# A change to a kernel

A Trainium2 kernel in raw Bass. Each change is traced through the code before it is run; then its result is given, and at the end why.

## The inputs

From the reference program:

~~~python
D_MODEL = 1024
BATCH = 1
SEQ = 512
DEPTH = 1
D_MIX = D_MODEL
GLA_HEADS = 4
GLA_DV = D_MIX // 2 // GLA_HEADS
GLA_DK = GLA_DV // 2
GLA_LOWRANK = 16
GLA_TAU = 16.0
GLA_CHUNK = 64
SWA_HEADS = 8
SWA_KV_HEADS = 2
SWA_HD = (D_MIX - GLA_HEADS * GLA_DV) // SWA_HEADS
SWA_WINDOW = 128
D_FF = 2816
CONV_K = 3
EPS = 1e-6
GLA_Q = GLA_HEADS * GLA_DK
GLA_K = GLA_HEADS * GLA_DK
GLA_V = GLA_HEADS * GLA_DV
GLA_R = GLA_HEADS * GLA_DV
SWA_Q = SWA_HEADS * SWA_HD
SWA_K = SWA_KV_HEADS * SWA_HD
SWA_V = SWA_KV_HEADS * SWA_HD
SPLITS = (GLA_Q, GLA_K, GLA_V, GLA_R, GLA_LOWRANK, SWA_Q, SWA_K, SWA_V)
P_IN = sum(SPLITS)
DEPTH_2 = 2
CHUNK = 64
Q_BLOCK = 128
N_A_LAYERS = DEPTH_2 // 2
N_B_LAYERS = DEPTH_2 - N_A_LAYERS
CONV_WIDTH = 31
D_FF_2 = 4 * D_MODEL
N_HEADS = 8
QK_NOPE_DIM = 128
QK_ROPE_DIM = 64
QK_HEAD_DIM = QK_NOPE_DIM + QK_ROPE_DIM
V_HEAD_DIM = 128
Q_LORA_RANK = 384
KV_LORA_RANK = 256
ROPE_BASE = 10000.0
RMS_EPS = 1e-6
LN_EPS = 1e-5
def setup_inputs(seed=0):
    out = dict(first_inputs(seed))
    for name, value in second_inputs(seed + 1).items():
        if name != "x":
            out[name + "_2"] = value
    return out
def setup_inputs(seed=0):
    import zlib
    import numpy as np
    out = dict(_drawn_inputs(seed))
    spreads = {}
    factors = {'mix_norm': 3.714,
     'b_alpha': 4.248,
     'gla_norm': 7.533,
     'q_norm': 8.0,
     'k_norm': 8.0,
     'sinks': 46.592,
     'ffn_norm': 5.154,
     'conv_b': 4.861,
     'conv_b_pw1_2': 22.92,
     'mla_q_norm_g_2': 14.218,
     'mix_pre_g_2': 4.415,
     'mix_post_g_2': 6.663,
     'ffn_pre_g_2': 5.66,
     'ffn_post_g_2': 6.447,
     'conv_b_dw_2': 8.0,
     'conv_ln_g_2': 7.412,
     'conv_ln_b_2': 8.0,
     'conv_b_pw2_2': 8.0,
     'kv_in_g_2': 4.255,
     'kv_norm_g_2': 5.19}
    for name, (base, spread) in spreads.items():
        noise = np.random.default_rng([zlib.crc32(name.encode()), seed]).standard_normal(out[name].shape)
        drawn = base * np.exp(spread * noise) if base else spread * noise
        out[name] = __import__('jax').numpy.asarray(drawn.astype(out[name].dtype))
    for name, factor in factors.items():
        out[name] = (out[name] * factor).astype(out[name].dtype)
    return out
~~~

## The kernel

This version passes the check below. Parts that the changes do not touch are left out, as marked.

~~~python
from contextlib import ExitStack
import numpy as np
import concourse.bass as bass
from concourse import mybir
F32 = mybir.dt.float32
F32R = mybir.dt.float32r
I32 = mybir.dt.int32
ALU = mybir.AluOpType
ACT = mybir.ActivationFunctionType
AX_X = mybir.AxisListType.X
P = 128
SEQ = 512
D = 1024
KD = D // P
UNIT = 1024
RING = 4
AHEAD = 3
EPS = 1e-6
LN_EPS = 1e-5
NEG = -1e30
GLA_H, GLA_DK, GLA_DV, GLA_RANK, CHUNK = 4, 64, 128, 16, 64
SWA_H, SWA_KV, SWA_HD, WINDOW = 8, 2, 64, 128
D_FF = 2816
UP_PAIRS = D_FF // P
PAIRS_A = 12
# ... lines 26 to 31 stand in the diff
NCH = SEQ // CHUNK
USE_LOOPS = True
PRODUCTS = [
# ... lines 35 to 41 stand in the diff
]
UNIT0, TILE0 = {}, {}
_u = _t = 0
for _name, _units, _tiles in PRODUCTS:
    UNIT0[_name], TILE0[_name] = _u, _t
    _u, _t = _u + _units, _t + _tiles
N_UNITS = _u
SPLITS = [
    ("mix", 8), ("attn", 8), ("ffn", 8), ("prodA", PAIRS_A), ("prodB", PAIRS_B), ("pre0", 8), ("conv", 8),
# ... lines 51 to 53 left out
SPLIT0 = {}
_x = 0
for _name, _n in SPLITS:
    SPLIT0[_name] = _x
# ... lines 58 to 87 left out
def program(nc, xT, stream, vectors, w_alpha, consts, consts1, consts2, outT, stage=99):
    ctx = ExitStack()
    with ctx:
        def sb(name, shape, dtype=F32, where=ctx):
            return where.enter_context(nc.sbuf_tensor(name, shape, dtype))
        def sem(name):
            return ctx.enter_context(nc.semaphore(name))
# ... lines 95 to 97 left out
        w_hi = [sb(f"w_hi{i}", [P, UNIT], F32R) for i in range(RING)]
        w_lo = [sb(f"w_lo{i}", [P, UNIT], F32R) for i in range(RING)]
# ... lines 100 to 102 left out
        TW = SEQ + 8
        tmp = [sb(f"tmp{i}", [P, TW]) for i in range(6)]
        ssum = sb("ssum", [P, SEQ])
        r_pre = sb("r_pre", [P, SEQ])
# ... lines 107 to 112 left out
        a_hi = sb("a_hi", [P, KD * SEQ], F32R, at_a)
        a_lo = sb("a_lo", [P, KD * SEQ], F32R, at_a)
# ... lines 115 to 125 left out
        big = ExitStack()
# ... lines 127 to 137 left out
        z_v = sb("z_v", [P, NB * SEQ], where=big)
        z_sk = sb("z_sk", [P, P + SEQ], where=big)
        z_vs = sb("z_vs", [P, NB * P], where=big)
        z_lr = sb("z_lr", [P, SEQ], where=big)
        w_al = sb("w_al", [P, 256], where=big)
        big.close()
        z_r = m[:, 0:4 * SEQ]
        gla_a23 = m[:, 4 * SEQ:6 * SEQ]
        big = ExitStack()
        g_hi = sb("g_hi", [P, 16 * SEQ], F32R, big)
        g_lo = sb("g_lo", [P, 16 * SEQ], F32R, big)
        big.close()
        big = ExitStack()
# ... lines 151 to 156 stand in the diff
        v_tok = sb("v_tok", [P, NB * MLA_H * V_DIM], where=big)
        small_mla = ExitStack()
        b_hi = sb("b_hi", [P, KD * SEQ], F32R, small_mla)
        b_lo = sb("b_lo", [P, KD * SEQ], F32R, small_mla)
        small_mla.close()
        small_mla = ExitStack()
# ... lines 163 to 165 left out
        big.close()
# ... lines 167 to 172 left out
        bank = [ctx.enter_context(nc.psum_tensor(f"bank{i}", [P, SEQ], F32)) for i in range(8)]
# ... lines 174 to 179 left out
        unit_used = sem("unit_used")
        out_read = sem("out_read")
        xhi_ready = sem("xhi_ready")
# ... lines 183 to 188 left out
        def T(t, k, w=SEQ):
            return t[:, k * w:(k + 1) * w]
        def col(name, k=0):
            c = COL0[name] + k
            return cols[:, c:c + 1]
        def col_at(name, k):
            return cols[:, bass.ds(COL0[name] + k, 1)]
        def f(x):
            return x.bitcast(F32)
# ... lines 198 to 234 left out
        p_zero = sem("p_zero")
# ... lines 236 to 255 left out
        swa_pv = sem("swa_pv")
        taps_a = sem("taps_a")
        taps_b = sem("taps_b")
        tap_mid = sem("tap_mid")
        tap_one = sem("tap_one")
        gated = sem("gated")
# ... lines 262 to 268 stand in the diff
        ln_silu = sem("ln_silu")
        h_ready = sem("h_ready")
        hid_sq = sem("hid_sq")
        rope_sw = sem("rope_sw")
        rope_t = sem("rope_t")
        rope_done = sem("rope_done")
        mla_sc = sem("mla_sc")
        mla_mx = sem("mla_mx")
        mla_exp = sem("mla_exp")
        mla_pn = sem("mla_pn")
        mla_tr = sem("mla_tr")
        mla_ev = sem("mla_ev")
        mla_ea = sem("mla_ea")
# ... lines 282 to 287 stand in the diff
            return j if j < 6 else j + 3
        block = ctx.enter_context(nc.Block())
        @block.sync
        def _(sp):
            def load(n, slot):
                if not isinstance(n, int) or n >= RING:
                    sp.wait_ge(wlo_ready, n - RING + 1)
                src = stream[bass.ds(n * P, P), :] if not isinstance(n, int) else stream[n * P:(n + 1) * P, :]
                sp.dma_start(w_raw[slot][:, :], src).then_inc(w_landed[slot], 16)
# ... lines 297 to 321 left out
        def _(pool):
            def add_squares(name):
                for k in range(1, STAT_TILES[name] - 1):
# ... lines 325 to 327 left out
                    pool.tensor_tensor(ssum[:, :], ssum[:, :], sq_buf[(k - 1) % 2], ALU.add).then_inc(sum_added, 1)
            def gate_products(name, pairs):
                base = 0 if name == "prodA" else PAIRS_A
                def body(i):
                    for j in range(2):
                        pool.wait_ge(gated, 2 * i + (base + j + 1))
                        pool.wait_ge(taps_b, 2 * i + (base + j + 1))
# ... lines 335 to 337 left out
            def hidden_squares(half):
                def body(i):
                    for j in range(4):
                        pool.wait_ge(out_read, 4 * i + (TILE0[f"ff1{half[1]}{half[0]}"] + j + 1))
                        pool.wait_ge(x_ready, 4 * i + (SPLIT0[f"hid{half}"] + j - 1))
                        pool.tensor_tensor(tmp[2 + j % 2][:, 0:SEQ], tmp[j % 2][:, 0:SEQ], tmp[j % 2][:, 0:SEQ],
                                           ALU.mult).then_inc(hid_sq, 1)
                looped(pool, 4, body)
            pool.memset(z_sk[:, 0:P], 0.0).then_inc(p_zero, 1)
# ... lines 347 to 356 left out
            pool.wait_ge(unit_used, UNIT0["wout"])
            pool.memset(gla_a[:, :], 0.0).then_inc(p_zero, 1)
            pool.memset(gla_a23, 0.0).then_inc(p_zero, 1)
# ... lines 360 to 362 left out
            for i in range(2):
                pool.memset(tmp[i][:, 0:2], 0.0).then_inc(p_zero, 1)
            gate_products("prodA", PAIRS_A)
            gate_products("prodB", PAIRS_B)
            add_squares("pre0")
            if stage < 4:
                return
# ... lines 370 to 377 stand in the diff
                else:
                    pool.wait_ge(mean_add, k)
                    pool.tensor_tensor(ssum[:, :], ssum[:, :], T(cv, k), ALU.add).then_inc(mean_add, 1)
            add_squares("ln_var")
            add_squares("post0")
            add_squares("ffpre0")
# ... lines 384 to 398 left out
        def _(act):
            def w_hi_of(n, slot):
                if isinstance(n, int) and n >= N_UNITS:
                    return
                rounds = (n - slot) // RING + 1 if isinstance(n, int) else None
                assert rounds is not None
                act.wait_ge(w_landed[slot], 16 * rounds)
                if n >= RING:
                    act.wait_ge(unit_used, n - RING + 1)
                act.activation(w_hi[slot][:, :], w_raw[slot][:, :], ACT.Copy).then_inc(whi_ready, 1)
            def w_hi_loop(n0, i, j):
# ... lines 410 to 414 left out
                act.wait_ge(unit_used, 4 * i + (n - RING + 1))
                act.activation(w_hi[slot][:, :], w_raw[slot][:, :], ACT.Copy).then_inc(whi_ready, 1)
            def square(name, k, src, n=D):
# ... lines 418 to 425 left out
                act.activation(dst, src, ACT.Square, scale=float(n) ** -0.5).then_inc(sq_ready, 1)
            def load_sqrt(no):
                act.activation(small[:, 64 + no:65 + no], small[:, 60:61], ACT.Sqrt)
            def take_root(name, dst, eps=EPS):
                c = 4 * STAT_NO[name]
                act.wait_ge(stat_done, STAT_NO[name] + 1)
                act.activation(rms[:, c:c + NB], bank[4][:, 0:NB], ACT.Sqrt,
                               bias=small[:, 60:61] if eps == EPS else small[:, 61:62]).then_inc(rms_ready, 1)
                act.wait_ge(spread_done, STAT_NO[name] + 1)
                act.activation(dst[:, :], bank[4][:, :], ACT.Copy).then_inc(r_ready, 1)
            def x_hi(dst, k, src, gain):
                act.activation(T(dst, k), src, ACT.Identity, scale=gain).then_inc(xhi_ready, 1)
# ... lines 438 to 447 left out
            for n in range(z0, z0 + 6):
                w_hi_of(n + AHEAD, (n + AHEAD) % RING)
                if n < z0 + 5:
                    src = T(z_sq, n) if n < 4 else z_sk[:, P:]
# ... lines 452 to 456 left out
                    act.activation(swa_sq_buf(n), src, ACT.Square, scale=SWA_HD ** -0.5).then_inc(swa_sq, 1)
# ... lines 458 to 500 left out
            act.activation(gla_e[:, :], gla_e[:, :], ACT.Exp, scale=-1.0).then_inc(a_chain, 1)
            act.wait_ge(a_chain, 2)
            act.activation(gla_e[:, :], gla_e[:, :], ACT.Ln, bias=1.0).then_inc(gla_l, 1)
            act.wait_ge(gla_cum, 2)
            act.activation(gla_e[:, :], gla_b[:, :], ACT.Exp, scale=1.0 / 16).then_inc(gla_exp, 1)
            act.activation(gla_ke[:, :], gla_b[:, :], ACT.Exp, scale=-1.0 / 16).then_inc(gla_exp, 1)
            act.wait_ge(gla_cum, 3)
            act.activation(gla_kd[:, :], gla_kd[:, :], ACT.Exp, scale=1.0 / 16).then_inc(gla_exp, 1)
            last = gla_b[:, :].rearrange("p (t n c) -> p t n c", t=2, c=CHUNK)[:, :, :, CHUNK - 1]
            act.activation(small[:, 8:8 + 2 * NCH].rearrange("p (t n) -> p t n", t=2), last, ACT.Exp,
                           scale=1.0 / 16).then_inc(gla_exp, 1)
            act.wait_ge(gla_pe, 8)
            act.activation(T(gla_kdt, 1), bank[6][:, :], ACT.Copy).then_inc(gla_exp, 1)
            for t in range(4):
                act.activation(T(z_r, t), T(z_r, t), ACT.Silu).then_inc(silu_r, 1)
            load_sqrt(len(STATS) + 1)
            for hd in range(GLA_H):
                act.wait_ge(gla_pe, 13 + hd)
                act.activation(gla_sq_buf(hd), bank[hd][:, :], ACT.Square, scale=GLA_DV ** -0.5).then_inc(gla_sq, 1)
# ... lines 520 to 522 left out
            for hd in range(GLA_H):
# ... lines 524 to 526 left out
                act.activation(T(og_hi, hd), tmp[hd][:, 0:SEQ], ACT.Copy).then_inc(xhi_ready, 1)
            for k in range(8):
                w_hi_of(UNIT0["wout"] + k + AHEAD, (UNIT0["wout"] + k + AHEAD) % RING)
                act.wait_ge(out_read, TILE0["wout"] + k + 1)
# ... lines 531 to 538 left out
            def up(name, split, first_pair, pairs):
                n0, x0 = UNIT0[name], SPLIT0[split]
                def body(i):
                    for j in range(2):
                        pr = first_pair + j + 1
                        w_hi_loop(n0, i, 2 * j)
                        act.wait_ge(out_read, 4 * i + (TILE0[name] + 2 * j + 1))
                        act.activation(tmp[2][:, 0:SEQ], tmp[0][:, 2:2 + SEQ], ACT.Identity,
                                       scale=conv_col(i, first_pair + j, 0, 2), bias=conv_col(i, first_pair + j, 0, 3))\
                            .then_inc(tap_mid, 1)
                        w_hi_loop(n0, i, 2 * j + 1)
                        act.wait_ge(out_read, 4 * i + (TILE0[name] + 2 * j + 2))
                        act.activation(tmp[3][:, 0:SEQ], tmp[1][:, 2:2 + SEQ], ACT.Identity,
                                       scale=conv_col(i, first_pair + j, 1, 2), bias=conv_col(i, first_pair + j, 1, 3))\
# ... lines 553 to 555 left out
                        act.activation(tmp[4][:, 0:SEQ], tmp[2][:, 0:SEQ], ACT.Silu).then_inc(gated, 1)
                        act.wait_ge(prod, 2 * i + pr)
                        act.activation(at(g_hi, 2 * i + j), tmp[4][:, 0:SEQ], ACT.Copy).then_inc(xhi_ready, 1)
# ... lines 559 to 562 left out
            act.wait_ge(p_zero, 5)
            act.wait_ge(r_ready, STAT_NO["ffn"] + 1)
            up("upA", "prodA", 0, PAIRS_A)
            for n in range(UNIT0["downA"], UNIT0["upB"]):
                w_hi_of(n + AHEAD, (n + AHEAD) % RING)
            up("upB", "prodB", PAIRS_A, PAIRS_B)
            for k in range(KD):
                if k % 4 == 0:
                    first = UNIT0["downB"] + k // 4 * (PAIRS_B // 2)
                    for n in range(first, first + PAIRS_B // 2):
                        w_hi_of(n + AHEAD, (n + AHEAD) % RING)
                act.wait_ge(out_read, TILE0["downB"] + k + 1)
                x_hi(a_hi, k, T(h, k), col("pre", k))
                if k == 7:
                    load_sqrt(STAT_NO["pre0"])
                square("pre0", k, T(h, k))
# ... lines 579 to 591 stand in the diff
                act.wait_ge(cen_ready, k + 1)
                square("ln_var", k, T(cv, k))
# ... lines 594 to 602 stand in the diff
                        n = UNIT0[product] + per_tile_units * k + u + AHEAD
                        w_hi_of(n, n % RING)
                    act.wait_ge(out_read, TILE0[product] + k + 1)
                    if k == 7:
                        load_sqrt(STAT_NO[stat])
                    square(stat, k, T(m, k))
                take_root(stat, r_post)
            def next_operand(h0, gain, g0, stat):
                for k in range(KD):
                    act.wait_ge(h_ready, h0 + k + 1)
                    x_hi(a_hi, k, T(h, k), col(gain, g0 + k))
# ... lines 614 to 619 left out
            def feed_forward(layer):
                for half in range(2):
# ... lines 622 to 624 left out
                    def body(i):
                        for j in range(4):
                            w_hi_loop(n0, i, j)
                            act.wait_ge(out_read, 4 * i + (t0 + j + 1))
                            act.activation(at(g_hi, 4 * i + j), tmp[j % 2][:, 0:SEQ], ACT.Square)\
                                .then_inc(xhi_ready, 1)
# ... lines 631 to 646 left out
            for k in range(2):
                act.wait_ge(out_read, TILE0["dkv"] + k + 1)
                square("ckv", k, T(c_kv, k), KV_RANK)
            act.wait_ge(unit_used, UNIT0["dq"])
            for k in range(2):
                x_hi(a_hi, k, T(c_kv, k), col("ckv_norm", k))
            for k in range(3):
                act.wait_ge(out_read, TILE0["dq"] + k + 1)
# ... lines 655 to 660 left out
            for i in range(MLA_H):
# ... lines 662 to 674 left out
                act.activation(probT[:, SEQ:2 * SEQ], bank[6][:, :], ACT.Copy).then_inc(mla_ea, 1)
                act.wait_ge(mla_pv, i + 1)
                act.activation(T(a_hi, i), bank[4][:, :], ACT.Copy).then_inc(xhi_ready, 1)
# ... lines 678 to 681 left out
        def _(pe):
            def three(out, w0, w1, x0, x1, start, stop):
                pe.matmul(out, w0, x0, start=start, stop=False)
                pe.matmul(out, w0, x1, start=False, stop=False)
                return pe.matmul(out, w1, x0, start=False, stop=stop)
# ... lines 687 to 692 left out
            def unit_ready(n, i=0):
                pe.wait_ge(wlo_ready, n + 1 + 4 * i if isinstance(i, int) else 4 * i + (n + 1))
            def tile_of_eight(n, slot, out, hi, lo, k0=0, start=True, stop=True):
                for k in range(8):
                    last = three(out, T(w_hi[slot], k, P), T(w_lo[slot], k, P), *x_tile(hi, lo, k0 + k),
                                 start and k == 0, stop and k == 7)
                last.then_inc(unit_used, 1)
# ... lines 700 to 725 left out
            def three_tiles(name, hi, lo, split, stat_name=None):
                n0 = UNIT0[name]
                for k in range(8):
                    k_ready(split, k)
                    for j in range(3):
                        if k == 0:
                            unit_ready(n0 + j)
                            bank_free(name, j)
                        slot = (n0 + j) % RING
                        last = three(bank[j][:, :], T(w_hi[slot], k, P), T(w_lo[slot], k, P), *x_tile(hi, lo, k),
                                     k == 0, k == 7)
                        if k == 7:
                            last.then_inc(unit_used, 1)
                            if j == 0 and stat_name:
                                stat(stat_name)
                if stat_name:
                    spread(stat_name)
            def tiles(name, count, hi, lo, split=None, stat_name=None):
                n0 = UNIT0[name]
                if split:
                    three_tiles(name, hi, lo, split, stat_name)
                for j in range(3 if split else 0, count):
                    n = n0 + j
                    unit_ready(n)
                    bank_free(name, j)
                    tile_of_eight(n, n % RING, bank[j % 4][:, :], hi, lo)
# ... lines 752 to 911 left out
            def up(name, split, pairs):
                n0 = UNIT0[name]
                def body(i):
                    for j in range(4):
                        unit_ready(n0 + j, i)
                        pe.wait_ge(out_read, 4 * i + (TILE0[name] + j - 3))
                        tile_of_eight(n0 + j, (n0 + j) % RING, bank[j % 4][:, :], a_hi, a_lo)
                if split:
# ... lines 920 to 923 left out
                    def rest(i):
                        for j in range(4):
                            unit_ready(n0 + 4 + j, i)
                            pe.wait_ge(out_read, 4 * i + (TILE0[name] + j + 1))
# ... lines 928 to 931 left out
            def down(name, split, kts):
                n = UNIT0[name]
                for g in range(2):
                    for u in range(kts // 2):
                        unit_ready(n)
                        for kk in range(2):
                            k = 2 * u + kk
                            k_ready(split, k)
                            for j in range(4):
                                if k == 0:
                                    pe.wait_ge(out_read, TILE0[name])
                                w = slice((4 * kk + j) * P, (4 * kk + j + 1) * P)
                                last = three(bank[4 * g + j][:, :], w_hi[n % RING][:, w], w_lo[n % RING][:, w],
                                             T(g_hi, k), T(g_lo, k), k == 0, k == kts - 1)
                        last.then_inc(unit_used, 1)
                        n += 1
            up("upA", "ffn", PAIRS_A)
            down("downA", "prodA", PAIRS_A)
            pe.wait_ge(out_read, TILE0["upB"])
            up("upB", None, PAIRS_B)
            down("downB", "prodB", PAIRS_B)
            if stage < 4:
# ... lines 954 to 963 stand in the diff
            spread("ln_var")
            tiles("pw2", 8, a_hi, a_lo, "conv")
            stat("post0")
            spread("post0")
            if stage < 5:
                tiles("ff1a0", 1, a_hi, a_lo, "ffpre0", "ffpre0")
                return
            def feed_forward(layer):
                up(f"ff1a{layer}", f"ffpre{layer}", 8)
                for half in range(2):
                    c = "ab"[half]
                    if half:
                        pe.wait_ge(out_read, TILE0[f"ff1b{layer}"])
# ... lines 977 to 979 left out
                    pe.wait_ge(x_ready, SPLIT0[f"hid{layer}{c}"] + 16)
# ... lines 981 to 997 left out
            pe.wait_ge(out_read, TILE0["dkv"] + 3)
# ... lines 999 to 1003 left out
            for u in range(2):
# ... lines 1005 to 1014 left out
                last.then_inc(unit_used, 1)
            for u in range(2):
# ... lines 1017 to 1023 left out
                last.then_inc(unit_used, 1)
            for u in range(6):
# ... lines 1026 to 1036 left out
                last.then_inc(unit_used, 1)
            for t in range(4):
                pe.wait_ge(out_read, TILE0["uq"] + 8 + t + 1)
# ... lines 1040 to 1085 left out
        def _(dve):
# ... lines 1087 to 1095 left out
            def lo_ahead(n, i=None):
                n += AHEAD
                if isinstance(i, int):
                    n, i = n + 4 * i, None
                lo(n, n % RING, i)
            def unit_done(n, i=None):
                dve.wait_ge(unit_used, n + 1 if i is None else 4 * i + (n + 1))
            def x_lo(no, dst_lo, dst_hi, k, src, gain=None):
                dve.wait_ge(xhi_ready, no + 1)
                if gain is None:
                    ins = dve.tensor_tensor(T(dst_lo, k), src, f(T(dst_hi, k)), ALU.subtract)
                else:
                    ins = dve.scalar_tensor_tensor(T(dst_lo, k), src, gain, f(T(dst_hi, k)), ALU.mult, ALU.subtract)
                ins.then_inc(x_ready, 1)
# ... lines 1110 to 1235 left out
            for c in range(NCH - 1):
                for t in range(2):
# ... lines 1238 to 1241 left out
                    else:
                        s_old = gla_s[:, (t * NCH + c) * GLA_DV:(t * NCH + c + 1) * GLA_DV]
                        dve.wait_ge(gla_ev, 5 + 2 * (c - 1) + t + 1)
                        dve.scalar_tensor_tensor(s_new, s_old, small[:, 8 + t * NCH + c:9 + t * NCH + c], cs,
                                                 ALU.mult, ALU.add).then_inc(gla_ev, 1)
            dve.wait_ge(gla_rms, 1)
            dve.reciprocal(r_tok[:, RC_GLA:RC_GLA + 16], rms[:, RC_GLA:RC_GLA + 16]).then_inc(gla_r, 1)
            for hd in range(GLA_H):
# ... lines 1250 to 1252 left out
                dve.scalar_tensor_tensor(tmp[hd][:, 0:SEQ], bank[hd][:, :], col("gla_norm"), T(z_r, hd),
                                         ALU.mult, ALU.mult).then_inc(o_done, 1)
# ... lines 1255 to 1257 left out
            for k in range(8):
# ... lines 1259 to 1261 left out
                dve.tensor_tensor(T(h, k), T(h, k), bank[k % 4][:, :], ALU.add).then_inc(out_read, 1)
# ... lines 1263 to 1271 left out
            def up(name, split, first_pair, pairs):
                n0, x0 = UNIT0[name], SPLIT0[split]
                def body(i):
                    for j in range(2):
                        pr = first_pair + j + 1
                        for half in range(2):
                            lo_ahead(n0 + 2 * j + half, i)
                            unit_done(n0 + 2 * j + half, i)
                            dve.tensor_tensor(tmp[half][:, 2:2 + SEQ], bank[2 * j + half][:, :], r_pre[:, :],
                                              ALU.mult).then_inc(out_read, 1)
                        for half in range(2):
                            dve.wait_ge(tap_mid, 4 * i + (2 * (pr - 1) + half + 1))
                            dve.scalar_tensor_tensor(tmp[2 + half][:, 0:SEQ], tmp[half][:, 1:1 + SEQ],
                                                     conv_col(i, first_pair + j, half, 1), tmp[2 + half][:, 0:SEQ],
                                                     ALU.mult, ALU.add).then_inc(tap_one, 1)
                        for half in range(2):
                            dve.wait_ge(tap_one, 4 * i + (2 * (pr - 1) + half + 1))
                            dve.scalar_tensor_tensor(tmp[2 + half][:, 0:SEQ], tmp[half][:, 0:SEQ],
                                                     conv_col(i, first_pair + j, half, 0), tmp[2 + half][:, 0:SEQ],
                                                     ALU.mult, ALU.add).then_inc(taps_a if half == 0 else taps_b, 1)
                        no = x0 + j
                        dve.wait_ge(xhi_ready, 2 * i + (no + 1))
# ... lines 1294 to 1296 left out
            def down(name, units, final):
# ... lines 1298 to 1300 left out
                for g in range(2):
# ... lines 1302 to 1305 left out
                    for j in range(4):
# ... lines 1307 to 1309 left out
                        if final:
                            x_lo(SPLIT0["pre0"] + k, a_lo, a_hi, k, T(h, k), col("pre", k))
            scaled("ffn")
            dve.wait_ge(p_zero, 5)
            up("upA", "prodA", 0, PAIRS_A)
            down("downA", PAIRS_A, False)
            up("upB", "prodB", PAIRS_A, PAIRS_B)
            down("downB", PAIRS_B, True)
            take_r("pre0")
            if stage < 4:
                for k in range(KD):
# ... lines 1321 to 1356 stand in the diff
            take_r("ln_var")
            scaled("ln_var")
            for k in range(KD):
# ... lines 1360 to 1366 stand in the diff
                unit_done(n)
                dve.tensor_scalar(T(m, k), bank[k % 4][:, :], col("b_pw2", k), None, ALU.add).then_inc(out_read, 1)
            def post_norm(stat, gain, g0, h0, split=None, next_gain=None, ng0=0):
                take_r(stat)
                scaled(stat)
                for k in range(KD):
                    link(dve.scalar_tensor_tensor(T(m, k), T(m, k), col(gain, g0 + k), r_post[:, :],
                                                  ALU.mult, ALU.mult))
                    dve.tensor_tensor(T(h, k), T(h, k), T(m, k), ALU.add)\
                        .then_inc(h_ready if split else out_ready, 1)
                    if split and k:
                        x_lo(SPLIT0[split] + k - 1, a_lo, a_hi, k - 1, T(h, k - 1), col(next_gain, ng0 + k - 1))
# ... lines 1379 to 1386 left out
            def feed_forward(layer):
                scaled(f"ffpre{layer}")
                for half in range(2):
                    c = "ab"[half]
                    n0, t0, x0 = UNIT0[f"ff1{c}{layer}"], TILE0[f"ff1{c}{layer}"], SPLIT0[f"hid{layer}{c}"]
                    def body(i):
                        for j in range(4):
                            lo_ahead(n0 + j, i)
                            unit_done(n0 + j, i)
                            dve.scalar_tensor_tensor(tmp[j % 2][:, 0:SEQ], bank[j][:, :], 0.0, r_pre[:, :],
                                                     ALU.max, ALU.mult).then_inc(out_read, 1)
                            dve.wait_ge(hid_sq, 4 * i + (32 * layer + 16 * half + j + 1))
                            dve.wait_ge(xhi_ready, 4 * i + (x0 + j + 1))
                            dve.tensor_tensor(at(g_lo, 4 * i + j), tmp[2 + j % 2][:, 0:SEQ], f(at(g_hi, 4 * i + j)),
                                              ALU.subtract).then_inc(x_ready, 1)
# ... lines 1402 to 1404 left out
                    def first(i):
# ... lines 1406 to 1410 left out
                    if half == 0:
                        looped(dve, 4, first)
                        dve.wait_ge(out_read, TILE0[name] + 8)
                    else:
                        for k in range(KD):
# ... lines 1416 to 1418 left out
                            dve.tensor_tensor(T(m, k), T(m, k), bank[k % 2][:, :], ALU.add).then_inc(out_read, 1)
# ... lines 1420 to 1429 left out
            for j in range(6):
# ... lines 1431 to 1433 left out
                dve.tensor_tensor(dests[j], bank[j % 3][:, :], r_pre[:, :], ALU.mult).then_inc(out_read, 1)
            def rotate(x, no):
# ... lines 1436 to 1440 left out
                dve.tensor_tensor(tmp[1][:, 0:SEQ], x, cst_b[:, COS:COS + SEQ], ALU.mult).then_inc(rope_t, 1)
                dve.wait_ge(rope_t, 2 * no + 2)
                dve.tensor_tensor(x, tmp[0][:, 0:SEQ], tmp[1][:, 0:SEQ], ALU.add).then_inc(rope_done, 1)
# ... lines 1444 to 1459 left out
            for u in range(2):
# ... lines 1461 to 1463 left out
                for b in range(NB):
                    c = 4 * STAT_NO["ckv"] + b
                    dve.tensor_scalar(T(v_tok, b, MLA_H * V_DIM)[:, u * SEQ:(u + 1) * SEQ], bank[b][:, :],
                                      r_tok[:, c:c + 1], None, ALU.mult).then_inc(out_read, 1)
            scaled("cq")
            for u in range(6):
# ... lines 1470 to 1472 left out
                for e in range(2):
                    j = 2 * u + e
                    dst = T(q_nope, j) if j < 8 else T(q_rope, j - 8)
                    dve.tensor_tensor(dst, bank[j % 4][:, :], r_pre[:, :], ALU.mult).then_inc(out_read, 1)
            for t in range(4):
                rotate(T(q_rope, t), 1 + t)
            def mla_max(i):
# ... lines 1480 to 1484 left out
                dve.tensor_scalar(nm, nm, -MLA_SCALE, None, ALU.mult).then_inc(mla_mx, 1)
            mla_max(0)
            for i in range(MLA_H):
# ... lines 1488 to 1490 left out
                for b in range(NB):
                    o = P * b * (b + 1) // 2
                    x = prob[:, o:o + (b + 1) * P]
                    dve.tensor_scalar(x, x, den[:, b:b + 1], None, ALU.mult).then_inc(mla_pn, 1)
# ... lines 1495 to 1519 left out
def _stream(a):
# ... lines 1521 to 1527 left out
    o = np.cumsum([0, qk, qk, vw, vw, GLA_RANK, SWA_H * SWA_HD, SWA_KV * SWA_HD, SWA_KV * SWA_HD])
    gq, gk, gv, gr, glr, sq, sk, sv = (w_in[:, o[i]:o[i + 1]] for i in range(8))
    low = np.zeros((D, P), np.float32)
    low[:, :GLA_RANK] = glr
    sqp = sq.reshape(D, 2, 4, SWA_HD).transpose(0, 2, 1, 3).reshape(D, SWA_H * SWA_HD)
    units = [_tiles(sqp), _tiles(sk), _tiles(sv), _tiles(gq), _tiles(gk), _tiles(low), _tiles(gr), _pairs(gv, 2, 512)]
    w_out = a["w_out"][0]
    swa_rows = w_out[vw:].reshape(2, 4, SWA_HD, D).transpose(1, 0, 2, 3).reshape(SWA_H * SWA_HD, D)
    units.append(_tiles(np.concatenate([swa_rows, w_out[:vw]])))
    up = _tiles(a["w_up"][0])
    down = a["w_down"][0]
    both = np.stack([up[:UP_PAIRS], up[UP_PAIRS:]], 1)
# ... lines 1540 to 1546 stand in the diff
        w2 = a["w_ff2_2"][layer]
        out = []
        for half in range(2):
            w = w2[half * 2048:(half + 1) * 2048].reshape(2, 1024, D)
            out += [w1[half * 16:(half + 1) * 16],
                    np.stack([_tiles(w[0]), _tiles(w[1])], 1).reshape(-1, P, UNIT)]
        return out
    units += ff(0)
    kr = a["kv_w_kr_2"]
    uq = a["mla_w_uq_2"][0].reshape(Q_RANK, MLA_H, NOPE + ROPE)
    units += [_tiles(a["kv_w_dkv_2"]), _tiles(np.concatenate([kr, kr], 1)), _tiles(a["mla_w_dq_2"][0])]
    units += [_pairs(a["kv_w_uk_2"], 2, 512), _pairs(a["kv_w_uv_2"], 2, 512)]
# ... lines 1559 to 1565 left out
def _vectors(a):
    def c(v):
        return v.reshape(-1, P).T
    conv = np.concatenate([a["conv_w"][0], a["conv_b"]], 0)
    conv = conv.reshape(4, 2, UP_PAIRS, P).transpose(3, 2, 1, 0).reshape(P, -1)
# ... lines 1571 to 1577 left out
def _consts():
    i = np.arange(P)
    both = np.concatenate([np.eye(P), np.ones((P, P)), np.full((P, P), 1.0 / D), i[:, None] == (i[None, :] ^ 32),
                           (i[:, None] // 64) == np.arange(2)[None, :]], 1).astype(np.float32)
# ... lines 1582 to 1588 left out
    first = np.where(np.arange(2 * WINDOW)[None, :] >= WINDOW, d, np.float32(NEG))
# ... lines 1590 to 1605 left out
    both, one, two = _consts()
# ... lines 1607 to 1620 left out
~~~

## The check

Each version is built for the chip and then run in the instruction-level simulator with its race detector on. The run must end, and the outputs must be finite and agree with the reference within bounds. A version can fail by a data race, a semaphore race, a deadlock, NaN or inf, wrong values, a read of memory that it has not written, or a refusal by the build. The simulator fills memory that was never written with NaN and refuses most reads of bytes that still belong to an earlier tile. The race detector takes semaphore waits and drains, with what follows from them, as order. Queue order serves between TensorE's matmuls and transposes, except in the row-tile case below; on another engine it does not order a compute instruction's write after an earlier compute instruction's read, whatever the distance. It also counts as data races, when nothing orders them, two engines on one PSUM bank and 32-partition quadrant, reads included; two matmuls from different row tiles of one tiling mode into one bank and quadrant; and two Pool instructions in which different Q7 cores both read or both write the same 16 partitions, the cores being counted from each operand's start partition. A wait on an engine's compute instruction covers its earlier compute instructions. Most reads of SBUF or PSUM bytes last written under another tensor's name are refused, padding included.

## Change 1, to the kernel above

~~~diff
--- before.py
+++ after.py
@@ -26,6 +26,8 @@
 PAIRS_B = UP_PAIRS - PAIRS_A
 D_FF_2 = 4096
 CONV_W = 31
+TAPS_PE = 12
+TAPS_DVE = CONV_W - TAPS_PE - 1
 MLA_H, NOPE, ROPE, V_DIM, Q_RANK, KV_RANK = 8, 128, 64, 128, 384, 256
 MLA_SCALE = float(NOPE + ROPE) ** -0.5
 NB = SEQ // P
@@ -35,7 +37,7 @@
     ("z", 19, 22), ("wout", 8, 8),
     ("upA", 2 * PAIRS_A, 2 * PAIRS_A), ("downA", PAIRS_A, 8),
     ("upB", 2 * PAIRS_B, 2 * PAIRS_B), ("downB", PAIRS_B, 8),
-    ("pw1", 16, 16), ("pw2", 8, 8),
+    ("pw1", 28, 16), ("pw2", 8, 8),
     ("ff1a0", 16, 16), ("ff2a0", 16, 8), ("ff1b0", 16, 16), ("ff2b0", 16, 8),
     ("dkv", 3, 3), ("dq", 3, 3), ("uk", 2, 8), ("uv", 2, 8), ("uq", 6, 12), ("wo", 8, 8),
     ("ff1a1", 16, 16), ("ff2a1", 16, 8), ("ff1b1", 16, 16), ("ff2b1", 16, 8),
@@ -151,6 +153,8 @@
         UW = SEQ + CONV_W - 1
         u_pad = sb("u_pad", [P, KD * UW], where=big)
         cv = sb("cv", [P, KD * SEQ], where=big)
+        u_hi = sb("u_hi", [P, 4 * UW], F32R, big)
+        u_lo = sb("u_lo", [P, 4 * UW], F32R, big)
         big.close()
         big = ExitStack()
         k_nope = sb("k_nope", [P, MLA_H * SEQ], where=big)
@@ -262,7 +266,11 @@
         prod = sem("prod")
         ug_sig = sem("ug_sig")
         u_ready = sem("u_ready")
-        dw_chain = sem("dw_chain")
+        uhi_ready = sem("uhi_ready")
+        ulo_ready = sem("ulo_ready")
+        last_tap = sem("last_tap")
+        dw_tap = sem("dw_tap")
+        cv_ready = sem("cv_ready")
         mean_add = sem("mean_add")
         cen_ready = sem("cen_ready")
         ln_ready = sem("ln_ready")
@@ -282,6 +290,13 @@
         mla_pv = sem("mla_pv")
         H0 = {"post0": 0, "ffpost0": 8, "post1": 16}
         last_unit = {1: UNIT0["wout"], 2: UNIT0["upA"], 3: UNIT0["pw1"], 4: UNIT0["ff1a0"] + 1, 5: UNIT0["dkv"]}
+        def conv_step(s):
+            n = UNIT0["pw1"] + (4 + 7 * (s - 1) if s else 0)
+            first = range(n, n + 4) if s < KD // 2 else range(n, n)
+            taps = range(first.stop, first.stop + 3) if s else range(n, n)
+            return first, taps
+        def conv_bank(c):
+            return bank[4 + c % 4]
         def o_tiles(k):
             return (T(os_hi, k), T(os_lo, k)) if k < 4 else (T(og_hi, k - 4), T(og_lo, k - 4))
         def z_out(j):
@@ -370,8 +385,11 @@
             pool.wait_ge(unit_used, UNIT0["pw1"])
             for k in range(KD):
                 pool.memset(u_pad[:, k * UW:k * UW + CONV_W - 1], 0.0).then_inc(p_zero, 1)
+            for t in (u_hi, u_lo):
+                for k in range(4):
+                    pool.memset(t[:, k * UW:k * UW + CONV_W - 1].bitcast(F32), 0.0).then_inc(p_zero, 1)
             for k in range(KD - 1):
-                pool.wait_ge(dw_chain, 2 * CONV_W * (k // 2 + 1))
+                pool.wait_ge(cv_ready, k + 1)
                 if k == 0:
                     pool.wait_ge(stat_done, STAT_NO["ln_var"])
                     pool.tensor_copy(ssum[:, :], T(cv, 0)).then_inc(mean_add, 1)
@@ -579,13 +597,33 @@
             take_root("pre0", r_pre)
             if stage < 4:
                 return
-            for k in range(KD):
-                n = UNIT0["pw1"] + 2 * k
-                w_hi_of(n + AHEAD, (n + AHEAD) % RING)
-                w_hi_of(n + 1 + AHEAD, (n + 1 + AHEAD) % RING)
-                act.wait_ge(out_read, TILE0["pw1"] + 2 * k + 2)
-                act.activation(tmp[1][:, 0:SEQ], tmp[1][:, 0:SEQ], ACT.Sigmoid, bias=col("b_pw1", 8 + k))\
-                    .then_inc(ug_sig, 1)
+            def conv_operand(k):
+                act.wait_ge(u_ready, k + 1)
+                if k >= 4:
+                    act.wait_ge(unit_used, conv_step(k // 2 - 1)[1].stop)
+                src = u_pad[:, k * UW + CONV_W - 1:(k + 1) * UW]
+                act.activation(u_hi[:, (k % 4) * UW + CONV_W - 1:(k % 4 + 1) * UW], src, ACT.Copy)\
+                    .then_inc(uhi_ready, 1)
+                act.activation(T(cv, k), src, ACT.Identity, scale=col("w_dw", k * CONV_W + CONV_W - 1),
+                               bias=col("b_dw", k)).then_inc(last_tap, 1)
+            for s in range(KD // 2 + 1):
+                first, taps = conv_step(s)
+                for n in first:
+                    w_hi_of(n + AHEAD, (n + AHEAD) % RING)
+                    q = n - first.start
+                    k = 2 * s + q // 2
+                    if q % 2:
+                        act.wait_ge(out_read, TILE0["pw1"] + 2 * k + 2)
+                        gate = tmp[2 * (k % 2) + 1][:, 0:SEQ]
+                        act.activation(gate, gate, ACT.Sigmoid, bias=col("b_pw1", 8 + k)).then_inc(ug_sig, 1)
+                    elif q:
+                        conv_operand(k - 1)
+                for n in taps:
+                    w_hi_of(n + AHEAD, (n + AHEAD) % RING)
+                    if n == taps.start and s < KD // 2:
+                        conv_operand(2 * s + 1)
+                if s == 0:
+                    conv_operand(1)
             load_sqrt(STAT_NO["ln_var"])
             act.wait_ge(mean_done, 1)
             for k in range(KD):
@@ -594,9 +632,8 @@
             take_root("ln_var", r_post, LN_EPS)
             for k in range(KD):
                 act.wait_ge(ln_ready, k + 1)
-                act.activation(T(cv, k), T(cv, k), ACT.Silu, bias=col("ln_b", k)).then_inc(ln_silu, 1)
-                act.wait_ge(ln_silu, k + 1)
-                act.activation(T(a_hi, k), T(cv, k), ACT.Copy).then_inc(xhi_ready, 1)
+                act.activation(T(a_hi, k), T(cv, k), ACT.Silu, bias=col("ln_b", k)).then_inc(xhi_ready, 1)
+                act.activation(T(m, k), T(cv, k), ACT.Silu, bias=col("ln_b", k)).then_inc(ln_silu, 1)
             def after(product, stat, per_tile_units):
                 for k in range(KD):
                     for u in range(per_tile_units):
@@ -954,10 +991,32 @@
                 stat("pre0")
                 return
             pe.wait_ge(out_read, TILE0["pw1"])
-            tiles("pw1", 16, a_hi, a_lo, "pre0", "pre0")
+            for s in range(KD // 2 + 1):
+                first, taps = conv_step(s)
+                if s == 0:
+                    three_tiles("pw1", a_hi, a_lo, "pre0", "pre0")
+                for n in first:
+                    q = n - first.start
+                    if s or q == 3:
+                        unit_ready(n)
+                        pe.wait_ge(out_read, TILE0["pw1"] + max(4 * s + q - 3, 0))
+                        tile_of_eight(n, n % RING, bank[q][:, :], a_hi, a_lo)
+                for n in taps:
+                    unit_ready(n)
+                    for i in range(8):
+                        e, tap = divmod(8 * (n - taps.start) + i, TAPS_PE)
+                        c = 2 * (s - 1) + e
+                        if tap == 0:
+                            pe.wait_ge(ulo_ready, c + 1)
+                            if c >= 4:
+                                pe.wait_ge(cv_ready, c - 3)
+                        o = (c % 4) * UW + tap
+                        last = three(conv_bank(c)[:, :], T(w_hi[n % RING], i, P), T(w_lo[n % RING], i, P),
+                                     u_hi[:, o:o + SEQ], u_lo[:, o:o + SEQ], tap == 0, tap == TAPS_PE - 1)
+                    last.then_inc(unit_used, 1)
             pe.wait_ge(mean_add, KD - 1)
             pe.matmul(bank[4][:, :], cst[:, MEAN:MEAN + P], ssum[:, :], start=True, stop=False)
-            pe.wait_ge(dw_chain, 2 * CONV_W * (KD // 2))
+            pe.wait_ge(cv_ready, KD)
             pe.matmul(bank[4][:, :], cst[:, MEAN:MEAN + P], T(cv, KD - 1), start=False, stop=True).then_inc(mean_done, 1)
             pe.wait_ge(cen_ready, KD)
             stat("ln_var")
@@ -1321,36 +1380,58 @@
                     dve.memset(small[:, 24 + k:25 + k], 0.0).then_inc(out_ready, 1)
                 return
             scaled("pre0")
-            dve.wait_ge(p_zero, 5 + KD)
-            for k in range(KD):
-                n = UNIT0["pw1"] + 2 * k
-                for e in range(2):
-                    lo_ahead(n + e)
-                    unit_done(n + e)
-                    if k:
-                        dve.wait_ge(u_ready, k)
-                    dve.tensor_tensor(tmp[e][:, 0:SEQ], bank[(2 * k + e) % 4][:, :], r_pre[:, :], ALU.mult)\
-                        .then_inc(out_read, 1)
+            dve.wait_ge(p_zero, 5 + KD + 8)
+            def glu(k):
                 dve.wait_ge(ug_sig, k + 1)
-                u = u_pad[:, k * UW + CONV_W - 1:(k + 1) * UW]
-                dve.scalar_tensor_tensor(u, tmp[0][:, 0:SEQ], col("b_pw1", k), tmp[1][:, 0:SEQ], ALU.add, ALU.mult)\
-                    .then_inc(u_ready, 1)
-                if k % 2:
-                    dve.wait_ge(u_ready, k + 1)
-                    base = (k // 2) * 2 * CONV_W
-                    for tap in range(CONV_W):
-                        for e in range(2):
-                            c = k - 1 + e
-                            src = u_pad[:, c * UW + tap:c * UW + tap + SEQ]
-                            wc = col("w_dw", c * CONV_W + tap)
-                            if tap:
-                                dve.wait_ge(dw_chain, base + 2 * tap + e - 1)
-                            if tap == 0:
-                                dve.tensor_scalar(T(cv, c), src, wc, col("b_dw", c), ALU.mult, ALU.add)\
-                                    .then_inc(dw_chain, 1)
-                            else:
-                                dve.scalar_tensor_tensor(T(cv, c), src, wc, T(cv, c), ALU.mult, ALU.add)\
-                                    .then_inc(dw_chain, 1)
+                b = 2 * (k % 2)
+                dve.scalar_tensor_tensor(u_pad[:, k * UW + CONV_W - 1:(k + 1) * UW], tmp[b][:, 0:SEQ],
+                                         col("b_pw1", k), tmp[b + 1][:, 0:SEQ], ALU.add, ALU.mult).then_inc(u_ready, 1)
+            def operand_lo(k):
+                dve.wait_ge(uhi_ready, k + 1)
+                o = (k % 4) * UW + CONV_W - 1
+                dve.tensor_tensor(u_lo[:, o:o + SEQ], u_pad[:, k * UW + CONV_W - 1:(k + 1) * UW],
+                                  f(u_hi[:, o:o + SEQ]), ALU.subtract).then_inc(ulo_ready, 1)
+            def tap_ops(p, start, count):
+                for q in range(start, min(start + count, 2 * TAPS_DVE)):
+                    c, tap = 2 * p + q % 2, TAPS_PE + q // 2
+                    if q < 2:
+                        dve.wait_ge(last_tap, c + 1)
+                    else:
+                        dve.wait_ge(dw_tap, 2 * TAPS_DVE * p + q - 1)
+                    dve.scalar_tensor_tensor(T(cv, c), u_pad[:, c * UW + tap:c * UW + tap + SEQ],
+                                             col("w_dw", c * CONV_W + tap), T(cv, c), ALU.mult, ALU.add)\
+                        .then_inc(dw_tap, 1)
+            def add_pe_taps(p):
+                unit_done(conv_step(p + 1)[1].stop - 1)
+                dve.wait_ge(dw_tap, 2 * TAPS_DVE * (p + 1))
+                for c in (2 * p, 2 * p + 1):
+                    dve.tensor_tensor(T(cv, c), T(cv, c), conv_bank(c)[:, :], ALU.add).then_inc(cv_ready, 1)
+            for s in range(KD // 2 + 1):
+                first, taps = conv_step(s)
+                units = list(first) + list(taps)
+                share = -(-2 * TAPS_DVE // len(units))
+                for q, n in enumerate(units):
+                    lo_ahead(n)
+                    if n in first:
+                        k, e = 2 * s + q // 2, q % 2
+                        unit_done(n)
+                        if k >= 2:
+                            dve.wait_ge(u_ready, k - 1)
+                        dve.tensor_tensor(tmp[2 * (k % 2) + e][:, 0:SEQ], bank[q][:, :], r_pre[:, :], ALU.mult)\
+                            .then_inc(out_read, 1)
+                    if q == 0 and s >= 2:
+                        add_pe_taps(s - 2)
+                    if s:
+                        tap_ops(s - 1, q * share, share)
+                    if n in first and q % 2:
+                        glu(2 * s + q // 2)
+                    if n in first and q == 2:
+                        operand_lo(2 * s)
+                    if n in taps and n == taps.start and s < KD // 2:
+                        operand_lo(2 * s + 1)
+                if s == 0:
+                    operand_lo(1)
+            add_pe_taps(KD // 2 - 1)
             dve.wait_ge(mean_done, 1)
             for k in range(KD):
                 dve.tensor_tensor(T(cv, k), T(cv, k), bank[4][:, :], ALU.subtract).then_inc(cen_ready, 1)
@@ -1360,7 +1441,8 @@
                 dve.scalar_tensor_tensor(T(cv, k), T(cv, k), col("ln_g", k), r_post[:, :], ALU.mult, ALU.mult)\
                     .then_inc(ln_ready, 1)
             for k in range(KD):
-                x_lo(SPLIT0["conv"] + k, a_lo, a_hi, k, T(cv, k))
+                dve.wait_ge(ln_silu, k + 1)
+                x_lo(SPLIT0["conv"] + k, a_lo, a_hi, k, T(m, k))
             for k in range(KD):
                 n = UNIT0["pw2"] + k
                 lo_ahead(n)
@@ -1540,7 +1622,13 @@
     units += [both[:PAIRS_A].reshape(-1, P, UNIT), _pairs(down[:PAIRS_A * P], 2, 512)]
     units += [both[PAIRS_A:].reshape(-1, P, UNIT), _pairs(down[PAIRS_A * P:], 2, 512)]
     pw1 = _tiles(a["conv_w_pw1_2"][0])
-    units.append(np.stack([pw1[:KD], pw1[KD:]], 1).reshape(-1, P, UNIT))
+    pw1 = np.stack([pw1[:KD], pw1[KD:]], 1).reshape(KD // 2, 4, P, UNIT)
+    taps = a["conv_w_dw_2"][0][:TAPS_PE].reshape(TAPS_PE, KD, P).transpose(1, 0, 2)
+    diag = np.zeros((KD, TAPS_PE, P, P), np.float32)
+    diag[:, :, np.arange(P), np.arange(P)] = taps
+    diag = diag.reshape(KD // 2, 3, 8, P, P).transpose(0, 1, 3, 2, 4).reshape(KD // 2, 3, P, UNIT)
+    for s in range(KD // 2 + 1):
+        units += ([pw1[s]] if s < KD // 2 else []) + ([diag[s - 1]] if s else [])
     units.append(_tiles(a["conv_w_pw2_2"][0]))
     def ff(layer):
         w1 = _tiles(a["w_ff1_2"][layer])
~~~

### Trace

1. Hunks in order.
 - Constants: TAPS_PE=12, TAPS_DVE=31-12-1=18.
 - PRODUCTS: pw1 goes from 16 to 28 units, still 16 tiles.
 - SBUF: u_hi and u_lo, [P, 4*542] F32R each, join the `big` stack after cv.
 - Semaphores: dw_chain goes; uhi_ready, ulo_ready, last_tap, dw_tap and cv_ready come.
 - Helpers: conv_step and conv_bank (banks 4 to 7).
 - Pool: eight more memsets on p_zero; the mean sum waits on cv_ready.
 - Act: conv_operand, sigmoids on tmp[1]/tmp[3], two Silu per LN tile.
 - PE: diagonal-weight taps interleaved with pw1.
 - DVE: split taps, then add_pe_taps.
 - LN lo: source moves from cv to m.
 - Host: the stream is interleaved with diagonals.

2. Unit numbering. With U=UNIT0["pw1"]: s=0 gives first U..U+3 and no taps. s=1 gives n=U+4, first U+4..7, taps U+8..10. s=2 starts U+11, s=3 U+18. s=4 starts at U+25, first empty, taps U+25..27. The total is 28. The host emits pw1[0], then pw1[1], diag[0], up to pw1[3], diag[2], diag[3]: the same order. A shift by 12 units keeps each slot modulo 4. The `after("pw2")` code uses UNIT0, so it follows.

3. Diagonal layout. `diag` is [KD,12,P,P]; reshape(4,3,8,P,P) flattens (2 channels, 12 taps) to 24 blocks, and transpose(0,1,3,2,4) gives [4,3,P,8,P], with UNIT=1024 as 8 blocks of P. PE block index 8*u+i gives divmod by 12: e, tap. Block 11 is e=0, tap 11; block 12 is e=1, tap 0. They match. A diagonal as lhsT gives w*u per partition. taps reshape(12,8,P) maps channel k*128+p, as `col("w_dw", ...)` needs.

4. Tap coverage. PE does 0..11, DVE 12+q//2 for q in 0..35, hence 12..29, Act tap 30 with bias: src at offset CONV_W-1=30. All 31 are covered once. Shares: s=1..3 have 7 units, share=ceil(36/7)=6, 42≥36. s=4 has 3 units, share=12, 36. Complete.

5. PE stage s=0. three_tiles does q=0..2 with stat/spread, then q==3 runs with bank[3]. Wait is TILE0+max(0,0). At s=1, q=0: out_read≥TILE0+1, bank 0 evacuated. Banks 0..3 only. Are banks 4..7 free at the first taps? bank[4] held stat and spread of pre0, read by Act in take_root, before r_ready. The taps at s=1 wait ulo_ready≥1, which follows uhi_ready and u_ready, which follow r_pre: r_ready came after Act's read of bank 4. Banks 5..7 were last read by DVE in downB, before pre0 tiles finish; DVE reads of down appear earlier in its stream than ulo, and a wait on an engine's compute instruction covers its earlier compute instructions. Closed.

6. PE c≥4 waits cv_ready≥c-3: c=4 reuses bank 4 after add of channel 0 (cv_ready 1). c=5 waits 2. Right.

7. u_hi/u_lo slots. c%4. Act conv_operand(4) waits unit_used≥conv_step(1)[1].stop=U+11, when channels 0,1's taps are done. k=5: k//2-1=1, the same. k=6: conv_step(2). stop=U+18. DVE reads f(u_hi) of slot c-4 for u_lo: the overwritten u_hi's DVE read preceded ulo_ready, which PE waited for, so unit_used covers it. u_lo write at k≥4: through uhi_ready, after unit_used. Padding columns 0..29 are zeroed by Pool; DVE waits p_zero≥5+8+8=21, matching 5+8+8 increments. PE sees it through ulo_ready; Act through u_ready. Left columns are never overwritten: data starts at column 30 of 542. Tap range o..o+512, with tap≤11, in its own slot: 542 wide. Fine. Does unit_used reach U+11 counted as a total? One increment per unit; yes.

8. SBUF space and overlay: u_hi/u_lo add 2*4*542*4=17344 bytes in the `big` overlay. u_pad+cv = 8*542*4+16384=33728; sum 51072. The same overlay base holds g_hi,g_lo of 2*16*2048=65536 bytes. So it fits. The Pool memsets wait unit_used≥U, all downB reads of g_hi/g_lo complete; g_lo writes and DVE's f(g_hi) reads precede PE. Closed.

9. Schedule trace for deadlock, s=0. Act: w_hi ahead for U+3, U+4 (n≥RING waits unit_used n-3). For n=U, w_hi_of(U+3) waits unit_used≥U. n=U+1: w_hi_of(U+4) waits U+1. With q=1: out_read≥TILE0+2, sigmoid on tmp[1]. n=U+2: wait U+2; elif q: conv_operand(0) waits u_ready 1. DVE: U, lo_ahead, unit_done(U), evacuation; U+1 likewise, glu(0) waits ug_sig 1. PE three_tiles needs U..U+2 weights, all loaded ahead before. DVE lo_ahead(U+2) loads lo U+5, presumably needing w_hi U+5, which waits unit_used U+2. PE's unit U+3 needs its weights and bank[3]. Act conv_operand(0) needs glu(0): done at DVE q=1 without needing more from Act. Fine. DVE q=2: lo U+5 needs Act's w_hi_of(U+5), before conv_operand(0) in Act order. DVE operand_lo(0) waits uhi_ready 1. q=3: sigmoid 1, glu(1), then both sides do operand 1.

10. s=1. Act: U+4..U+7, conv_operand(2) at q=2, sigmoid 3 at q=3, at n=U+8 w_hi(U+11) then conv_operand(3). DVE: q=0 tap_ops(0) waits last_tap 1, 2, given by conv_operand(0), (1). At n=U+8, index q=4: lo_ahead(U+8), no unit_done, tap_ops, operand_lo(3). Act w_hi_of(U+11) waits unit_used≥U+8, PE's unit U+7. PE unit U+8 then needs ulo 1; block 12 in U+9 needs ulo 2. Both issued in s=0. No cycle.

11. s=2. DVE at U+11 q=0: unit_done(U+11), evacuate, add_pe_taps(0): unit_done(conv_step(1).stop-1=U+10), dw_tap≥36. Done in s=1. Act conv_operand(4) at q=2 waits unit_used≥U+11. Fine. PE taps of s=2 (c=2,3) banks 6,7 need ulo 3. s=3 taps c=4 waits cv_ready≥1: from s=2. c=5: ≥2. s=3 DVE adds p=1. s=4: DVE units U+25..27, q==0 add_pe_taps(2) needs unit U+24, stop-1, with stop=U+25: done without Act's later work. lo_ahead(U+25) needs unit_used about U+25: the same. PE c=6 waits cv_ready≥3, given by p=1 in s=3. PE for U+25 needs ulo 7,8: operand_lo(6) at s=3 q=2, operand_lo(7) at taps of s=3. Act conv_operand(6) waits unit_used≥conv_step(2).stop=U+18. Good. conv_operand(7) at s=3 taps, n=U+22. Good.

12. tmp reuse. k parity picks tmp[0,1] or tmp[2,3]. DVE writing tmp for k≥2 waits u_ready≥k-1, that is glu(k-2) done. Act's sigmoid read-write of tmp[1] ended before ug_sig, awaited by glu. For k<2, tmp[2],tmp[3] were last touched in upB by Act/DVE/Pool; does order exist? Act's Silu/Copy on tmp[4] waits; Act reads tmp[2] before gated, Pool reads tmp[3] and gives prod, Act's xhi follows, DVE waits xhi. tmp[0] reads by Act precede gated too. downB's g_lo requires it. Closed. But square("pre0") sq buffers are in left-out lines; Act squares write tmp? `sq_buf` is unseen; Pool's and PE's reads finish before the pre0 stat, which r_pre awaits.

13. mean. Pool ssum: cv_ready≥k+1, tensor_copy T(cv,0); final PE waits cv_ready 8 and reads cv 7. PE writes bank[4] with MEAN: earlier reader of bank 4 is add_pe_taps(2) c=4, cv_ready 5. The first MEAN matmul waits only mean_add≥KD-1=7; Pool's last add, k=6, waits cv_ready≥7, which covers c=4's read. Bank 4 closes.

14. Rounds of cv and adds: T(cv,c) written by Act, last_tap, then DVE chain distance two: q waits 36p+q-1, so op q-2 is complete. q=2: needs ≥1. Right. Across p, q≥2 counts include the previous 36. add_pe_taps waits 36(p+1). In s=2, add_pe_taps(0) sits before tap_ops(1), so dw_tap is 36 then. Operands: one PSUM input; legal. Channel scalars SBUF.

15. LN. Act writes Silu into a_hi and m from cv. Who still uses a_hi? pw1's matmuls, finished through unit_used long before (ln_ready follows PE's ln_var). Is m free? m holds z and later products; its last reader in wout/GLA stage is far earlier. DVE writes T(m,k) in pw2 after x_lo reads of T(m,k) on the same engine: write after read, "queue order does not order a write after an earlier read" there. The pw2 evacuation k awaits unit_done(pw2+k), whose PE matmuls wait x_ready for conv k=0..7, incremented by those x_lo's. Ordered. m's Act write ln_silu precedes x_lo by wait. Is x_lo also waiting xhi_ready≥SPLIT0+k+1? Yes, that counts one per k as before. a_hi Silu against m Silu: the same function and inputs, so hi/lo residual agrees.

16. F32R rules. u_hi is written by activation Copy into F32R, like w_hi; u_lo by tensor_tensor into F32R, like a_lo. The padding memset writes `.bitcast(F32)`, though matmul reads those columns as F32R. Does a builder demand F32R producers? The Trainium skill does not say; the values are zero, exact in any rounding. PE reads u_hi at offset tap with 4-byte alignment: legal element alignment. Odd starts, such as tap 1, are aligned to 4 bytes. The bitcast is on an AP slice, as `f` does.

17. Pool memsets: p_zero total 21; earlier waits are for 5 at most. Later p_zero users, if any, are not printed. Two Pool memsets write separate columns of the same 16 partitions by the same cores: no cross-core clash. Pool memset of u_pad waited unit_used U; Act reads u_pad only from column 30; DVE reads padding after p_zero.

18. Act reads of cols and DVE reads of u_pad by tap_ops: glu increments u_ready; DVE tap_ops(p) read u_pad of channels c after last_tap, which follows u_ready. Same-engine RAW closed by Act's wait. operand_lo reads u_pad after uhi_ready, likewise. Act conv_operand writing T(cv,k): region cv beforehand was g_hi/g_lo, closed in step 8.

19. Weighing. The riskiest new access is PE reuse of bank 4..7 and u_hi slots; `pe.wait_ge(cv_ready, c - 3)` and `act.wait_ge(unit_used, conv_step(k // 2 - 1)[1].stop)` close it. What remains is the unseen builder's view of the bitcast memset and left-out lines. The forecast is that it passes.

Verdict before the run: it passes the check (chance of passing: 77 in 100).

### Result

The version passed the check.

## Why change 1 passed

A near version failed with a data race:

~~~text
PsumBankConflict: PSUM bank conflict (core 0): PE WRITE(bank4) and the earlier DVE READ(bank4) both use PSUM bank 4, partitions 0-31, and nothing orders them: the earlier instruction is DVE instruction #695 and engine PE is only synchronized with DVE instructions through #694.
Prior Instruction I-9153 : DVE TensorTensor out=[dt.float32@cv_set+3584:[[4096, 128], [1, 512]]] in=[dt.float32@cv_set+3584:[[4096, 128], [1, 512]], dt.float32@bank4_set:[[512, 128], [1, 512]]] op=AluOpType.add  update:S[cv_ready]++1
[cut]
~~~

From that version to this one:

~~~diff
--- before.py
+++ after.py
@@ -297,5 +297,5 @@
             return first, taps
         def conv_bank(c):
-            return bank[(5, 6, 7, 4)[c % 4]]
+            return bank[4 + c % 4]
         def o_tiles(k):
             return (T(os_hi, k), T(os_lo, k)) if k < 4 else (T(og_hi, k - 4), T(og_lo, k - 4))
~~~

The fragile place is the first MEAN matmul into `bank[4]`. PE issues it after `pe.wait_ge(mean_add, KD - 1)`, that is 7; `pe.wait_ge(cv_ready, KD)` comes only afterwards. Pool's seventh `mean_add` (k=6) follows `pool.wait_ge(cv_ready, k + 1)`, so PE then knows of seven `cv_ready` increments: the DVE adds of channels 0 to 6, not that of channel 7.

`return bank[4 + c % 4]` keeps this sufficient. Bank 4 serves channels 0 and 4, whose last reader is the fifth `cv_ready`. Channel 7 reads bank 7, which this matmul does not touch.

In the near version `(5, 6, 7, 4)[c % 4]` gave channels 3 and 7 bank 4. The message names the read: `cv_set+3584` is 7*512, channel 7's add out of bank 4. PE is synchronized through DVE #694, while the read is #695, so the eighth add was unordered against the PE write.

The rule is in the stated check and the message: two engines on one PSUM bank and quadrant need an order. The Trainium skill's PSUM page says the same of the chip, where a collision raises an error. The near version on a chip: not run.

The trace in hindsight. The forecast was right. Step 13 decided it: `mean_add` at 7 implies `cv_ready` at 7, and bank 4's last reader is channel 4, the fifth increment. Step 19 named another access as riskiest, PE's reuse of banks 4 to 7 and of the `u_hi` slots; its `cv_ready, c - 3` guards bank reuse between channels. Step 11 miscounts two `ulo_ready` needs, without effect on the verdict: `pe.wait_ge(ulo_ready, c + 1)` asks 4, not 3, for c=3, and unit U+25 holds blocks 0 to 7, all of channel 6, so it needs only 7; the wait for 8 comes at block 12, in U+26. 

Step 9 guessed at `lo`, whose body is left out ("presumably"). Steps 12 and 15 leaned on unprinted readers, and step 16 on unknown builder behaviour. The pass settles these doubts for the build and the simulator only.

To carry over. When per-channel PSUM banks are rotated and one bank is later reused by another matmul, find the last channel that reads that bank and check that the wait standing before the first reusing matmul counts that channel's read.
